# A change to a kernel

A Trainium2 kernel in Tile. Each change is traced through the code before it is run; then its result is given, and at the end why.

## The inputs

From the reference program:

~~~python
D_MODEL = 1024
BATCH = 1
SEQ = 1024
DEPTH = 1
SWA_Q_HEADS = 8
SWA_KV_HEADS = 2
SWA_GROUP = SWA_Q_HEADS // SWA_KV_HEADS
FOX_HEADS = 8
HEAD_DIM = D_MODEL // (SWA_Q_HEADS + FOX_HEADS)
D_SWA = SWA_Q_HEADS * HEAD_DIM
D_SWA_KV = SWA_KV_HEADS * HEAD_DIM
D_FOX = FOX_HEADS * HEAD_DIM
D_MIX = D_SWA + D_FOX
WINDOW = 128
BLOCK = 128
D_FF = 2816
MACARON = 0.5
ALPHA = (2.0 * DEPTH) ** 0.25
BETA = (8.0 * DEPTH) ** -0.25
LN_EPS = 1e-5
RMS_EPS = 1e-6
N_MODS = 9
IN_SPLITS = (D_SWA, D_SWA_KV, D_SWA_KV, D_FOX, D_FOX, D_FOX, FOX_HEADS)
D_IN = D_SWA + 2 * D_SWA_KV + 3 * D_FOX + FOX_HEADS
kernel_name = "hymba_swa_sink_fox_macaron_deepnorm_adaln"
_drawn_inputs = setup_inputs
def setup_inputs(seed: int = 0) -> dict:
    key = jax.random.key(seed)
    ks = jax.random.split(key, 32)
    f32 = jnp.float32
    L, D = DEPTH, D_MODEL
    nrm = lambda k, shape: jax.random.normal(k, shape, f32)
    x = nrm(ks[0], (BATCH, SEQ, D))
    c = nrm(ks[1], (BATCH, D))
    w_ada = nrm(ks[2], (L, D, N_MODS * D)) * (0.5 * D ** -0.5)
    b_ada = nrm(ks[3], (L, N_MODS * D)) * 0.01
    ffn1_w_gate = nrm(ks[4], (L, D, D_FF)) * D ** -0.5
    ffn1_w_up = nrm(ks[5], (L, D, D_FF)) * D ** -0.5
    ffn1_w_down = nrm(ks[6], (L, D_FF, D)) * (BETA * D_FF ** -0.5)
    w_q_a = nrm(ks[7], (L, D, D_SWA)) * D ** -0.5
    w_k_a = nrm(ks[8], (L, D, D_SWA_KV)) * D ** -0.5
    w_v_a = nrm(ks[9], (L, D, D_SWA_KV)) * (BETA * D ** -0.5)
    w_q_b = nrm(ks[10], (L, D, D_FOX)) * D ** -0.5
    w_k_b = nrm(ks[11], (L, D, D_FOX)) * D ** -0.5
    w_v_b = nrm(ks[12], (L, D, D_FOX)) * (BETA * D ** -0.5)
    w_f = nrm(ks[13], (L, D, FOX_HEADS)) * D ** -0.5
    w_in = jnp.concatenate([w_q_a, w_k_a, w_v_a, w_q_b, w_k_b, w_v_b, w_f], axis=-1)
    b_forget = 2.0 + 0.5 * nrm(ks[14], (L, FOX_HEADS))
    swa_sinks = 0.5 * nrm(ks[15], (L, SWA_Q_HEADS))
    grp_gain = 1.0 + 0.02 * nrm(ks[16], (L, D_MIX))
    w_out = nrm(ks[17], (L, D_MIX, D)) * (BETA * D_MIX ** -0.5)
    ffn2_w_gate = nrm(ks[18], (L, D, D_FF)) * D ** -0.5
    ffn2_w_up = nrm(ks[19], (L, D, D_FF)) * D ** -0.5
    ffn2_w_down = nrm(ks[20], (L, D_FF, D)) * (BETA * D_FF ** -0.5)
    ln1_g = 1.0 + 0.02 * nrm(ks[21], (L, D))
    ln1_b = 0.02 * nrm(ks[22], (L, D))
    ln2_g = 1.0 + 0.02 * nrm(ks[23], (L, D))
    ln2_b = 0.02 * nrm(ks[24], (L, D))
    ln3_g = 1.0 + 0.02 * nrm(ks[25], (L, D))
    ln3_b = 0.02 * nrm(ks[26], (L, D))
    return {"x": x, "c": c, "w_ada": w_ada, "b_ada": b_ada,
            "ffn1_w_gate": ffn1_w_gate, "ffn1_w_up": ffn1_w_up, "ffn1_w_down": ffn1_w_down,
            "w_in": w_in, "b_forget": b_forget, "swa_sinks": swa_sinks,
            "grp_gain": grp_gain, "w_out": w_out,
            "ffn2_w_gate": ffn2_w_gate, "ffn2_w_up": ffn2_w_up, "ffn2_w_down": ffn2_w_down,
            "ln1_g": ln1_g, "ln1_b": ln1_b, "ln2_g": ln2_g, "ln2_b": ln2_b,
            "ln3_g": ln3_g, "ln3_b": ln3_b}
def setup_inputs(seed=0):
    import zlib
    import numpy as np
    out = dict(_drawn_inputs(seed))
    spreads = {}
    factors = {'b_ada': 4.163,
     'swa_sinks': 6.107,
     'grp_gain': 16.62,
     'ln2_g': 2.862,
     'ln2_b': 2.816,
     'ln3_g': 7.774,
     'ln3_b': 7.832}
    for name, (base, spread) in spreads.items():
        noise = np.random.default_rng([zlib.crc32(name.encode()), seed]).standard_normal(out[name].shape)
        drawn = base * np.exp(spread * noise) if base else spread * noise
        out[name] = __import__('jax').numpy.asarray(drawn.astype(out[name].dtype))
    for name, factor in factors.items():
        out[name] = (out[name] * factor).astype(out[name].dtype)
    return out
~~~

## The kernel

This version passes the check below.

~~~python
import math
import concourse.bass as bass
import concourse.tile as tile
from concourse import mybir
from concourse._compat import with_exitstack
F32 = mybir.dt.float32
F32R = mybir.dt.float32r
AF = mybir.ActivationFunctionType
ALU = mybir.AluOpType
PSUM = bass.MemoryType.PSUM
DRAM = bass.MemoryType.DRAM
P = 128
D = 1024
S = 1024
HT = 512
KD = D // P
NT = S // P
DFF = 2816
NF = DFF // P
NG = NF // 2
HD = 64
NH = 8
ALPHA = 2.0 ** 0.25
LN_EPS = 1e-5
RMS_EPS = 1e-6
BIG = 1e30
QS = 1.0 / math.sqrt(HD)
NV1 = 5 * HD
NV2 = 5 * HD + NH
TAIL = 4
RING = dict(h=(14, 8192), z=(4, 4096), q=(4, 4096), w=(6, 4096), u=(6, 2048), t=(7, 2048), b=(2, 4096))
BANK = dict(mm=3, o=1, y=2, tp=2)
@with_exitstack
def layer_kernel(ctx, tc, xT, x, c, adaT, adab, wg1, wu1, wd1, wqk, wv1, wv2, bf, sinks,
                 gain, wout, wg2, wu2, wd2, lnrow, lncol, consts, albias, out):
    nc = tc.nc
    V, A, G, T, DMA = nc.vector, nc.scalar, nc.gpsimd, nc.tensor, nc.sync
    sb = ctx.enter_context(tc.tile_pool(name="sb", bufs=1))
    ps = ctx.enter_context(tc.tile_pool(name="ps", bufs=1, space=PSUM))
    dr = ctx.enter_context(tc.tile_pool(name="dr", bufs=1, space=DRAM))
    uid = [0]
    def mk(pool, shape, dt, tag, bufs):
        uid[0] += 1
        return pool.tile(shape, dt, tag=tag, name=f"{tag}_{uid[0]}", bufs=bufs)
    def st(tag, shape, dt=F32):
        assert 4 * math.prod(shape[1:]) <= RING[tag][1], (tag, shape)
        return mk(sb, shape, dt, tag, RING[tag][0])
    def const(shape, name, dt=F32):
        return sb.tile(shape, dt, tag=name, name=name, bufs=1)
    def small(shape, tag, bufs=2):
        return mk(sb, shape, F32, "s_" + tag, bufs)
    def psum(tag):
        return mk(ps, [P, HT], F32, tag, BANK[tag])
    def dram(shape, name, dt=F32):
        return dr.tile(shape, dt, tag=name, name=name, bufs=1)
    ident = const([P, P], "ident")
    upper = const([P, P], "upper")
    cmask = const([P, P], "cmask")
    ones = const([P, P], "ones")
    nhalf = const([P, 8], "nhalf")
    bcol = const([P, 72], "bcol")
    modc = const([P, 72], "modc")
    lnc = const([P, 6, KD], "lnc")
    gaincol = const([P, KD], "gaincol")
    bfb = const([P, NH], "bfb")
    sinkb = const([P, NH], "sinkb")
    nsink = const([P, NH], "nsink")
    def mod(m):
        return modc[:, m * KD:(m + 1) * KD]
    def mod_b(m):
        return bcol[:, m * KD:(m + 1) * KD]
    def split(hi, lo, src):
        A.copy(hi, src)
        V.tensor_tensor(lo, src, hi.bitcast(F32), ALU.subtract)
    def mm3(o, lh, ll, rh, rl, start, stop):
        T.matmul(o, lh, rh, start=start, stop=False)
        T.matmul(o, lh, rl, start=False, stop=False)
        T.matmul(o, ll, rh, start=False, stop=stop)
    def halves(t):
        return [t[:, :HT], t[:, HT:]]
    def htiles():
        return [st("h", [P, 4, HT], F32R) for _ in range(2)]
    silu = st("b", [P, D])
    def ada_mul(w, j):
        m = j // KD
        s = 0.125 if m in (2, 8) else 0.5
        V.tensor_tensor_reduce(w, w, silu, scale=s, scalar=bcol[:, j:j + 1], op0=ALU.mult,
                               op1=ALU.add, accum_out=modc[:, j:j + 1])
    def ada_block(m, d):
        j = m * KD + d
        w = st("q", [P, D])
        DMA.dma_start(w, adaT[j * P:(j + 1) * P, :])
        ada_mul(w, j)
    gate_row = dram([3, KD, P], "gate_row")
    def gate_store(i, m):
        pt = psum("tp")
        T.transpose(pt[:KD, :P], mod(m), ident)
        r = small([32, P], "row", 1)[:KD]
        A.copy(r, pt[:KD, :P])
        DMA.dma_start(gate_row[i], r)
    def gate_load(i):
        g = st("b", [P, D])
        DMA.dma_start(g, gate_row[i].rearrange("a b -> (a b)").partition_broadcast(P))
        return g
    def rows2(i, scale=None):
        rr = st("h", [P, 2, D])
        for q in range(2):
            DMA.dma_start(rr[:, q], lnrow[i + q].partition_broadcast(P))
            if scale is not None:
                G.tensor_scalar(rr[:, q], rr[:, q], scale, None, op0=ALU.mult)
        return [rr[:, 0], rr[:, 1]]
    def ln_stats(src):
        s6 = small([P, 2, 6], "bn", 4)
        V.bn_stats(s6[:, 0], src[:, :HT])
        V.bn_stats(s6[:, 1], src[:, HT:])
        mv = small([P, 2], "mv", 4)
        V.bn_aggr(mv, s6)
        ve = small([P, 1], "ve", 4)
        V.tensor_scalar(ve, mv[:, 1:2], LN_EPS, None, op0=ALU.add)
        rs = small([P, 1], "rs", 4)
        G.tensor_tensor(rs, ve, nhalf[:, :1], ALU.pow)
        return mv, rs
    def ln_norm(src):
        mv, rs = ln_stats(src)
        V.tensor_scalar(src, src, mv[:, 0:1], rs, op0=ALU.subtract, op1=ALU.mult)
    def fold_mod(i, msh, msc, name):
        scc = const([P, KD], name + "_sc")
        shc = const([P, KD], name + "_sh")
        V.tensor_tensor(scc, lnc[:, 2 * i], mod(msc), ALU.mult)
        V.tensor_tensor(shc, lnc[:, 2 * i + 1], mod(msc), ALU.mult)
        V.tensor_tensor(shc, shc, mod(msh), ALU.add)
        return scc, shc
    def ht_chunk(zn, m, d, dst):
        pt = psum("tp")
        for k in range(4):
            T.transpose(pt[:, k * P:(k + 1) * P], zn[k][:, d * P:(d + 1) * P], ident)
        A.activation(dst, pt, AF.Identity, bias=m[1][:, d:d + 1], scale=m[0][:, d:d + 1])
    ANAMES = ("A11", "S1", "A12", "A22", "S2", "S3", "S4")
    aT = [dram([7, NG, P, HT], f"aT{i}") for i in range(2)]
    def a_store(ai, g, a):
        def store(n, src):
            i = ANAMES.index(n)
            DMA.dma_start(aT[ai][i:i + 2, g].rearrange("q p c -> p q c"), src.rearrange("p (q c) -> p q c", q=2))
        (a11, a21), (a12, a22) = halves(a[0]), halves(a[1])
        s = st("q", [P, S])
        s4 = st("q", [P, HT])
        s2, s3 = halves(s)
        G.tensor_tensor(s3, a11, a21, ALU.subtract)
        G.tensor_tensor(a21, a21, a22, ALU.add)
        store("A11", a[0])
        G.tensor_tensor(s2, a21, a11, ALU.subtract)
        store("S2", s)
        store("A12", a[1])
        G.tensor_tensor(s4, a12, s2, ALU.subtract)
        DMA.dma_start(aT[ai][6, g], s4)
    def t_sum(n, hd, ops, d, eng):
        b11, b12 = halves(hd[d])
        b21, b22 = halves(hd[d + 4])
        if n == "T1":
            t = ops["t1", d] = st("t", [P, HT])
            eng.tensor_tensor(t, b12, b11, ALU.subtract)
        elif n == "T3":
            t = b12
            eng.tensor_tensor(t, b22, b12, ALU.subtract)
        elif n == "T2":
            t = b22
            eng.tensor_tensor(t, b22, ops["t1", d], ALU.subtract)
        else:
            t = b21
            eng.tensor_tensor(t, b21, b22, ALU.subtract)
        ops["s" + n, d] = t
    def t_split(n, ops, d):
        if n not in ops:
            ops[n] = htiles()
        split(ops[n][0][:, d], ops[n][1][:, d], ops["s" + n, d])
    ORDER = (1, 6, 2, 7, 5, 3, 4)
    ORDER0 = (1, 2, 5, 3, 6, 7, 4)
    def w_ops(w, c, order=ORDER):
        r = {}
        for i in range(2):
            for k in range(2):
                t = st("u", [P, 4 * P])
                DMA.dma_start(t, w[c + i, :, 4 * k:4 * k + 4, :].rearrange("p a b -> p (a b)"))
                r[i, k] = t
        res = {}
        def put(name, src):
            o = st("w", [P, 2, 4 * P], F32R)
            split(o[:, 0], o[:, 1], src)
            res[name] = o
        s1, s2 = st("t", [P, 4 * P]), st("t", [P, 4 * P])
        src = {1: r[0, 0], 2: r[0, 1], 3: r[0, 1], 4: r[1, 1], 5: s1, 6: s2, 7: r[1, 0]}
        for i in order:
            if i in (5, 6) and 0 not in res:
                res[0] = True
                G.tensor_tensor(s1, r[1, 0], r[1, 1], ALU.add)
                G.tensor_tensor(s2, s1, r[0, 0], ALU.subtract)
            if i == 7:
                G.tensor_tensor(r[1, 0], r[0, 0], r[1, 0], ALU.subtract)
            if i == 3:
                G.tensor_tensor(r[0, 1], r[0, 1], s2, ALU.subtract)
            put(i, src[i])
        return res
    BOP = {1: "B11", 2: "B21", 3: "B22", 4: "T4", 5: "T1", 6: "T2", 7: "T3"}
    BANKS = "y mm y o mm y mm".split()
    def product(i, wo, ops, bank):
        p = psum(bank)
        w, (bh, bl) = wo[i], ops[BOP[i]]
        for d in range(4):
            ds = slice(d * P, (d + 1) * P)
            mm3(p, w[:, 0, ds], w[:, 1, ds], bh[:, d], bl[:, d], d == 0, d == 3)
        return p
    def seven(wo, ops, use, order=ORDER):
        p = {}
        def pr(*need):
            for i in order[len(p):]:
                if all(j in p for j in need):
                    break
                p[i] = product(i, wo, ops, BANKS[len(p)])
            return p[need[0]]
        p1 = st("t", [P, HT])
        A.copy(p1, pr(1))
        if order[1] == 2:
            c11 = st("t", [P, HT])
            V.tensor_tensor(c11, pr(2), p1, ALU.add)
            use(0, 0, c11)
        u2 = st("t", [P, HT])
        V.tensor_tensor(u2, pr(6), p1, ALU.add)
        if order[1] != 2:
            V.tensor_tensor(p1, pr(2), p1, ALU.add)
            use(0, 0, p1)
        u3 = st("t", [P, HT])
        V.tensor_tensor(u3, pr(7), u2, ALU.add)
        V.tensor_tensor(u2, pr(5), u2, ALU.add)
        c22 = st("t", [P, HT])
        V.tensor_tensor(c22, pr(5), u3, ALU.add)
        use(1, 1, c22)
        V.tensor_tensor(u2, pr(3), u2, ALU.add)
        use(0, 1, u2)
        V.tensor_tensor(u3, pr(4), u3, ALU.add)
        use(1, 0, u3)
    def gu_group(g, wg, wu, ops, wo_g, ai, after_g, order):
        a = [st("z", [P, S]) for _ in range(2)]
        def use_gate(j, hf, t):
            s = halves(a[j])[hf]
            A.activation(s, t, AF.Tanh, scale=0.5)
            V.scalar_tensor_tensor(s, s, 1.0, t, op0=ALU.add, op1=ALU.mult)
        def use_up(j, hf, t):
            s = halves(a[j])[hf]
            V.tensor_tensor(s, s, t, ALU.mult)
        wo_u = w_ops(wu, 2 * g, order)
        seven(wo_g, ops, use_gate, order)
        nxt = after_g()
        seven(wo_u, ops, use_up, order)
        a_store(ai, g, a)
        return nxt
    def gate_up(wg, wu, ops, ai, g0, wo, order, hook=None):
        for g in range(g0, NG):
            wo = gu_group(g, wg, wu, ops, wo, ai, (lambda: w_ops(wg, 2 * g + 2)) if g + 1 < NG else (lambda: None),
                          order if g == g0 else ORDER)
            if hook:
                hook(g)
    DOWN = (("A11", "B11"), ("A12", "B21"), ("S4", "B22"), ("S2", "T2"), ("S1", "T1"), ("S3", "T3"), ("A22", "T4"))
    PBANKS = ("y y mm mm", "mm o y y", "mm mm mm o")
    def down(ai, wd, gate, alpha, load, steps_a, tail=TAIL):
        cols = [slice(0, HT), slice(HT, D)]
        raw = {}
        mixed = {}
        sums = {}
        def home(kind, g):
            if g < 8:
                if g % 4 == 0:
                    raw[kind, g // 4] = st("h", [P, 4, HT])
                t = raw[kind, g // 4][:, g % 4]
            else:
                if g not in mixed:
                    mixed[g] = st("h", [P, 4, HT])
                t = mixed[g][:, ("B11", "B21", "B22", "B12").index(kind)]
            i, j = int(kind[1]) - 1, int(kind[2]) - 1
            DMA.dma_start(t, wd[(2 * g + i) * P:(2 * g + i + 1) * P, cols[j]])
            raw[kind, 0, g] = t
            return t
        def weight(kind, g):
            if kind in ("B11", "B21", "B22"):
                return home(kind, g)
            if kind == "T2":
                b12 = home("B12", g)
                b11, b21, b22 = (raw[k, 0, g] for k in ("B11", "B21", "B22"))
                G.tensor_tensor(b11, b12, b11, ALU.subtract)
                t = st("t", [P, HT])
                V.tensor_tensor(t, b22, b11, ALU.subtract)
                G.tensor_tensor(b21, t, b21, ALU.subtract)
                return t
            if kind == "T1":
                b12 = raw["B12", 0, g]
                G.tensor_tensor(b12, raw["B22", 0, g], b12, ALU.subtract)
            return raw[{"T1": "B11", "T3": "B12", "T4": "B21"}[kind], 0, g]
        def operands(an, bn, g, ring):
            if ring == "h":
                t = st("h", [P, 2, 2, HT], F32R)
                a, w = t[:, 0], t[:, 1]
            else:
                a, w = (st(q, [P, 2, HT], F32R) for q in (ring[0], ring[-1]))
            r = st("u", [P, HT])
            DMA.dma_start(r, aT[ai][ANAMES.index(an), g])
            split(a[:, 0], a[:, 1], r)
            split(w[:, 0], w[:, 1], weight(bn, g))
            return a, w
        def stash():
            return st("h", [P, 4, HT])
        def add_to(xt, k, n, s):
            y = xt[k][:, cols[n]]
            G.tensor_tensor(s, s, gate[:, cols[n]], ALU.mult)
            V.scalar_tensor_tensor(y, y, alpha, s, op0=ALU.mult, op1=ALU.add)
        def late_c12(k):
            V.tensor_tensor(x3[:, k], x3[:, k], u4[:, k], ALU.add)
            add_to(xs[0], k, 1, x3[:, k])
        todo = []
        xs = []
        for i, (an, bn) in enumerate(DOWN):
            banks = [psum(q) for q in PBANKS[i % 3].split()]
            def mul(a, w, g, k):
                mm3(banks[k], a[:, 0, k * P:(k + 1) * P], a[:, 1, k * P:(k + 1) * P], w[:, 0], w[:, 1],
                    g == 0, g == NG - 1)
            tl = tail if i == 6 else 1
            for g in range(NG - tl):
                a, w = operands(an, bn, g, "zw" if i < 4 else "w" if i < 5 or g % 2 else "h")
                for k in range(4):
                    mul(a, w, g, k)
                if (i, g) in ((0, 6), (4, 0)):
                    xs.append(load(i // 4))
                if todo:
                    for f in todo.pop(0):
                        f()
            aw = [operands(an, bn, g, "h" if i == 6 else "w") for g in range(NG - tl, NG)]
            if i in (0, 1, 2, 4):
                new = stash()
                if i == 0:
                    x1 = new
                elif i == 1:
                    x2 = new
                elif i == 2:
                    x3 = new
                else:
                    u4 = new
            for k in range(4):
                for j in range(tl):
                    mul(*aw[j], NG - tl + j, k)
                b = banks[k]
                if i in (0, 2):
                    A.copy(new[:, k], b)
                elif i in (1, 4):
                    V.tensor_tensor(new[:, k], x1[:, k], b, ALU.add)
                elif i == 3:
                    V.tensor_tensor(x1[:, k], x1[:, k], b, ALU.add)
                elif i == 5:
                    V.tensor_tensor(u4[:, k], u4[:, k], b, ALU.add)
                    V.tensor_tensor(x1[:, k], x1[:, k], b, ALU.add)
                else:
                    s = xs[1][k][:, cols[0]]
                    V.tensor_tensor(b, b, gate[:, cols[0]], ALU.mult)
                    V.tensor_tensor(s, s, b, ALU.subtract)
            if i == 1:
                todo = [[lambda k=k: add_to(xs[0], k, 0, x2[:, k])] for k in range(4)]
            elif i == 4:
                todo = [[lambda k=k: late_c12(k)] for k in range(4)] + steps_a(xs[0])
            elif i == 5:
                z = [[lambda k=k, n=n: add_to(xs[1], k, n, (x1, u4)[n][:, k])] for n in range(2) for k in range(4)]
                for j in range(8):
                    if j < len(todo):
                        todo[j] = z[j] + todo[j]
                    else:
                        todo.append(z[j])
        while todo:
            for f in todo.pop(0):
                f()
        return xs[1]
    for n in range(2):
        cs = slice(n * HT, (n + 1) * HT)
        DMA.dma_start(silu[:, cs], c[0, cs].partition_broadcast(P))
        th = st("t", [P, HT])
        A.activation(th, silu[:, cs], AF.Tanh, scale=0.5)
        V.scalar_tensor_tensor(silu[:, cs], th, 1.0, silu[:, cs], op0=ALU.add, op1=ALU.mult)
    DMA.dma_start(bcol, adab)
    for m in (1, 4, 7, 2, 5, 8):
        V.tensor_scalar(mod_b(m), mod_b(m), 1.0, 0.25 if m in (2, 8) else 1.0, op0=ALU.add, op1=ALU.mult)
    def weight_std(w, c, tag):
        res = []
        full = None if tag == "t" else [st(tag, [P, KD, P], F32R) for _ in range(2)]
        for k in range(2):
            r = st("u", [P, 4, P])
            DMA.dma_start(r, w[c, :, 4 * k:4 * k + 4, :])
            if full:
                hi, lo = (f[:, 4 * k:4 * k + 4] for f in full)
            else:
                hi, lo = (st(tag, [P, 4, P], F32R) for _ in range(2))
            split(hi, lo, r)
            res += [(hi[:, d], lo[:, d]) for d in range(4)]
        return res
    def start_ffn1():
        ops = {}
        hd = []
        blk = {}
        w0 = w1 = None
        p0 = [[psum("mm"), psum("mm")], [psum("mm"), psum("o")]]
        p1 = [[psum("y"), psum("y")], [psum("tp"), psum("tp")]]
        for d in range(KD):
            w = st("h", [P, 2, D])
            for m in range(2):
                j = m * KD + d
                DMA.dma_start(w[:, m], adaT[j * P:(j + 1) * P, :])
                ada_mul(w[:, m], j)
            t = st("z" if d < 4 else "q", [P, S])
            hd.append(t)
            DMA.dma_start(t, xT[d * P:(d + 1) * P, :])
            if d == 0:
                w0 = [weight_std(wg1, 0, "w"), weight_std(wu1, 0, "w")]
            G.tensor_scalar(t, t, modc[:, KD + d:KD + d + 1], modc[:, d:d + 1], op0=ALU.mult, op1=ALU.add)
            if d % 4 == 0:
                for hf in range(2):
                    blk[d // 4, hf] = htiles()
            for hf in range(2):
                hi, lo = blk[d // 4, hf]
                split(hi[:, d % 4], lo[:, d % 4], halves(t)[hf])
            if d == 0:
                w1 = [weight_std(wg1, 1, "w"), weight_std(wu1, 1, "t")]
            for w, p in ((w0, p0), (w1, p1)):
                for q in range(2):
                    for hf in range(2):
                        hi, lo = blk[d // 4, hf]
                        mm3(p[q][hf], w[q][d][0], w[q][d][1], hi[:, d % 4], lo[:, d % 4], d == 0, d == KD - 1)
            if d >= 4:
                for n in ("T1", "T3", "T2", "T4"):
                    t_sum(n, hd, ops, d - 4, G)
                for n in ("T1", "T2"):
                    t_split(n, ops, d - 4)
        ops["B11"], ops["B21"], ops["B22"] = blk[0, 0], blk[1, 0], blk[1, 1]
        for n in ("T3", "T4"):
            for d in range(4):
                t_split(n, ops, d)
        wo = w_ops(wg1, 2)
        a = [st("z", [P, S]) for _ in range(2)]
        for j, p in enumerate((p0, p1)):
            for hf in range(2):
                t = halves(a[j])[hf]
                A.activation(t, p[0][hf], AF.Tanh, scale=0.5)
                V.scalar_tensor_tensor(t, t, 1.0, p[0][hf], op0=ALU.add, op1=ALU.mult)
                V.tensor_tensor(t, t, p[1][hf], ALU.mult)
        a_store(0, 0, a)
        return ops, wo
    ops1, wo1 = start_ffn1()
    DMA.dma_start(ident, consts[0])
    DMA.dma_start(upper, consts[1])
    DMA.dma_start(cmask, consts[2])
    DMA.dma_start(lnc, lncol)
    DMA.dma_start(gaincol, gain)
    DMA.dma_start(bfb, bf[0].partition_broadcast(P))
    DMA.dma_start(sinkb, sinks[0].partition_broadcast(P))
    V.memset(ones, 1.0)
    V.memset(nhalf, -0.5)
    V.tensor_scalar(nsink, sinkb, -1.0, None, op0=ALU.mult)
    rest = [(m, d) for m in range(2, 9) for d in range(KD)]
    def hook1(g):
        for _ in range(6):
            if rest:
                m, d = rest.pop(0)
                ada_block(m, d)
                if d == KD - 1 and m in (2, 5, 8):
                    gate_store((2, 5, 8).index(m), m)
    gate_up(wg1, wu1, ops1, 0, 1, wo1, ORDER, hook1)
    xpark = [dram([S, D], f"xpark{i}") for i in range(2)]
    def tok(t):
        return slice(t * P, (t + 1) * P)
    def load_x1(hf):
        r = []
        for k in range(4):
            zt = st("qz"[hf], [P, D])
            DMA.dma_start(zt, x[tok(hf * 4 + k), :])
            r.append(zt)
        return r
    def affine(zt, rows):
        V.tensor_tensor(zt, zt, rows[0], ALU.mult)
        V.tensor_tensor(zt, zt, rows[1], ALU.add)
    def ln_steps(zt, hf, m, park, dst, split_to, rows=None):
        def norm(k):
            ln_norm(zt[k])
            if rows is None:
                keep(k)
        def keep(k):
            if rows is not None:
                affine(zt[k], rows)
            DMA.dma_start(park[tok(hf * 4 + k), :], zt[k])
        def chunk(d):
            t = dst(d)
            ht_chunk(zt, m, d, t)
            split_to(d, t)
        r = [lambda k=k: norm(k) for k in range(4)] + [lambda d=d: chunk(d) for d in range(KD)]
        return r if rows is None else r + [lambda k=k: keep(k) for k in range(4)]
    def run_all(steps):
        for s in steps:
            s()
    h2 = {0: [], 1: []}
    def h2_split(hf):
        def f(d, t):
            if d % 4 == 0:
                h2[hf].append(htiles())
            hi, lo = h2[hf][d // 4]
            if d % 2:
                A.copy(hi[:, d % 4], t)
            else:
                V.tensor_copy(hi[:, d % 4], t)
            V.tensor_tensor(lo[:, d % 4], t, hi[:, d % 4].bitcast(F32), ALU.subtract)
        return f
    def h2c(hf, d):
        hi, lo = h2[hf][d // 4]
        return hi[:, d % 4], lo[:, d % 4]
    def t_tile(d):
        return st("t", [P, HT])
    mod2 = fold_mod(0, 3, 4, "m2")
    r1 = []
    def steps1(z):
        r1.extend(rows2(0, ALPHA))
        s = ln_steps(z, 0, mod2, xpark[0], t_tile, h2_split(0), r1)
        return [[f] for f in s[:4]] + [[]] * 3 + [[f] for f in s[4:]]
    xb = down(0, wd1, gate_load(0), ALPHA, load_x1,
              steps1)
    vd = dram([10, S, P], "vd")
    fz = const([P, NT, NH], "fz")
    def wv_load(src, ncol):
        r = []
        for d0, nk in ((0, 3), (3, 3), (6, 2)):
            w = st("h", [P, 2, nk, ncol], F32R)
            for k in range(nk):
                s = st("u", [P, ncol])
                DMA.dma_start(s, src[:, d0 + k, :])
                split(w[:, 0, k], w[:, 1, k], s)
                r.append((w[:, 0, k], w[:, 1, k]))
        return r
    wva = wv_load(wv1, NV1)
    wvb = wv_load(wv2, NV2)
    run_all(ln_steps(xb, 1, mod2, xpark[0], t_tile, h2_split(1), r1))
    for hf in range(2):
        for pz, (w, ncol) in enumerate(((wva, NV1), (wvb, NV2))):
            for k in range(4):
                t = hf * 4 + k
                p = psum("mm")
                for d in range(KD):
                    hi, lo = h2c(hf, d)
                    mm3(p[:, :ncol], hi[:, k * P:(k + 1) * P], lo[:, k * P:(k + 1) * P],
                        w[d][0], w[d][1], d == 0, d == KD - 1)
                vs = st("w", [P, 5, P], F32R)
                pv = p[:, :5 * HD].rearrange("p (h c) -> p h c", h=5)
                A.copy(vs[:, :, :HD], pv)
                V.tensor_tensor(vs[:, :, HD:], pv, vs[:, :, :HD].bitcast(F32), ALU.subtract)
                DMA.dma_start(vd[pz * 5:pz * 5 + 5, tok(t), :].rearrange("h t c -> t h c"), vs.bitcast(F32))
                if pz:
                    V.tensor_tensor(fz[:, t], p[:, 5 * HD:NV2], bfb, ALU.add)
    fa, fw, fl = (st("t", [P, NT, NH]) for _ in range(3))
    def flat(t):
        return t.rearrange("p a b -> p (a b)")
    V.scalar_tensor_tensor(fa, fz, -1.0, fz, op0=ALU.mult, op1=ALU.max)
    A.activation(fa, fa, AF.Exp, scale=-1.0)
    V.tensor_scalar(fw, fa, 1.0, None, op0=ALU.add)
    A.activation(fl, fw, AF.Ln)
    V.scalar_tensor_tensor(fa, fw, -1.0, fa, op0=ALU.add, op1=ALU.subtract)
    V.reciprocal(fw, fw)
    V.tensor_tensor(fa, fa, fw, ALU.mult)
    V.tensor_tensor(fl, fl, fa, ALU.subtract)
    V.tensor_scalar(fz, fz, 0.0, None, op0=ALU.min)
    V.tensor_tensor(fl, fz, fl, ALU.subtract)
    pc = psum("tp")
    T.matmul(pc[:, :64], upper, flat(fl), start=True, stop=True)
    V.tensor_copy(flat(fw), pc[:, :64])
    pc = psum("tp")
    T.matmul(pc[:, :64], ones, flat(fl), start=True, stop=True)
    V.tensor_copy(flat(fz), pc[:, :64])
    for t in range(1, NT):
        V.tensor_tensor(fw[:, t], fw[:, t], fz[:, t - 1], ALU.add)
        if t + 1 < NT:
            V.tensor_tensor(fz[:, t], fz[:, t], fz[:, t - 1], ALU.add)
    pc = psum("tp")
    T.transpose(pc[:64, :P], flat(fw), ident)
    cum_sb = st("t", [64, P])
    A.copy(cum_sb, pc[:64, :P])
    cum_d = dram([NT, NH, P], "cum_d")
    DMA.dma_start(cum_d.rearrange("a b c -> (a b) c"), cum_sb)
    qkd = [dram([2, P, S], f"qkd{i}") for i in range(13)]
    order = [4, 0, 1, 2, 3, 5, 9, 6, 10, 7, 11, 8, 12]
    wpre = []
    def proj():
        if not wpre:
            wpre.append(weight_std(wqk, order[0], "w"))
        ci = order.pop(0)
        if order:
            wpre.append(weight_std(wqk, order[0], "w"))
        w = wpre.pop(0)
        isq = ci < 4 or 5 <= ci < 9
        for hf in range(2):
            p = psum("y")
            for d in range(KD):
                bh, bl = h2c(hf, d)
                mm3(p, w[d][0], w[d][1], bh, bl, d == 0, d == KD - 1)
            s = st("w", [P, 2, HT], F32R)
            if isq:
                A.mul(s[:, 0], p, -QS)
                V.scalar_tensor_tensor(s[:, 1], p, -QS, s[:, 0].bitcast(F32), op0=ALU.mult, op1=ALU.subtract)
            else:
                A.copy(s[:, 0], p)
                V.tensor_tensor(s[:, 1], p, s[:, 0].bitcast(F32), ALU.subtract)
            DMA.dma_start(qkd[ci][:, :, hf * HT:(hf + 1) * HT].rearrange("q p c -> p q c"), s.bitcast(F32))
    def q_stack(ci, e, tag):
        s = st(tag, [P, S], F32R)
        for q in range(2):
            DMA.dma_start(s[q * HD:(q + 1) * HD].bitcast(F32), qkd[ci][q, e * HD:(e + 1) * HD, :])
        return s
    def k_stack(ci, e, tag):
        r = []
        for q in range(2):
            s = st(tag, [P, S], F32R)
            for i in range(2):
                DMA.dma_start(s[i * HD:(i + 1) * HD].bitcast(F32), qkd[ci][q, e * HD:(e + 1) * HD, :])
            r.append(s)
        return r
    def v_load(h0):
        v = st("h", [P, NT, 2, P], F32R)
        for e in range(2):
            DMA.dma_start(v[:, :, e].bitcast(F32), vd[h0 + e].rearrange("(t p) c -> p t c", p=P))
        return v
    rd_d = [dram([n, NT, P], f"rd{i}") for i, n in enumerate((4, 4, 2, 2, 2, 2))]
    ond = [dram([P, S], f"ond{i}") for i in range(8)]
    def recip_rows(den, n, dst):
        V.reciprocal(den, den)
        pt = psum("tp")
        T.transpose(pt[:n, :P], den, ident)
        r = small([32, P], "row", 1)[:n]
        A.copy(r, pt[:n, :P])
        DMA.dma_start(dst.rearrange("a b c -> (a b) c"), r)
    def normalise(on, src, ssq, rt):
        for e in range(2):
            DMA.dma_start(rt[e * HD:(e + 1) * HD, :],
                          src[e].rearrange("a b -> (a b)").partition_broadcast(HD))
        V.tensor_tensor(on, on, rt, ALU.mult)
        G.tensor_tensor(rt, on, on, ALU.mult)
        G.tensor_tensor(ssq, ssq, rt, ALU.add)
    def grp_rstd(ssq, name):
        r = const([P, NT], name)
        pt = psum("tp")
        for t in range(NT):
            T.matmul(pt[:, t:t + 1], ssq[:, tok(t)], ones[:, :1], start=True, stop=True)
        V.tensor_scalar(r, pt[:, :NT], 1.0 / 512, RMS_EPS, op0=ALU.mult, op1=ALU.add)
        G.tensor_tensor(r, r, nhalf[:, :NT], ALU.pow)
        return r
    def half_rows(e):
        return slice(e * HD, (e + 1) * HD), slice((1 - e) * HD, (2 - e) * HD)
    for _ in range(5):
        proj()
    va = v_load(8)
    ssq_a = st("b", [P, S])
    G.memset(ssq_a, 0.0)
    def swa_group(g):
        if g == 0:
            ks = k_stack(4, g, "z")
            qs = [q_stack(2 * g + hh // 2, hh % 2, "zzqq"[hh]) for hh in range(4)]
        else:
            ks = k_stack(4, g, "q")
            qs = [q_stack(2 * g + hh // 2, hh % 2, "z") for hh in range(4)]
        ab = st("b", [P, 4, 256])
        DMA.dma_start(ab, albias[4 * g:4 * g + 4].rearrange("h p k -> p h k"))
        on = st("h", [P, 2, S])
        mneg = small([P, 4, NT], "mneg")
        den = small([P, 4, NT], "den4")
        spt = None
        for i in range(NT):
            if i % 2 == 0:
                spt = st("h", [P, 2, 4, 256])
            sp = spt[:, i % 2]
            k0 = max(i - 1, 0) * P
            c0 = P if i == 0 else 0
            w = 256 - c0
            for hp in range(2):
                pp = psum("mm")
                for e in range(2):
                    o = pp[:, e * 256:(e + 1) * 256]
                    q = qs[2 * hp + e][:, tok(i)]
                    T.matmul(o, q, ks[0][:, k0:k0 + 256], start=True, stop=False)
                    T.matmul(o, q, ks[1][:, k0:k0 + 256], start=False, stop=True)
                for e in range(2):
                    hh = 2 * hp + e
                    V.tensor_tensor_reduce(sp[:, hh, c0:], pp[:, e * 256:e * 256 + w], ab[:, hh, c0:], scale=1.0,
                                           scalar=nsink[:, 4 * g + hh:4 * g + hh + 1], op0=ALU.add, op1=ALU.min,
                                           accum_out=mneg[:, hh, i:i + 1])
                    A.activation(sp[:, hh, c0:], sp[:, hh, c0:], AF.Exp, bias=mneg[:, hh, i:i + 1], scale=-1.0,
                                 accum_out=den[:, hh, i:i + 1])
            po = psum("o")
            js = [1] if i == 0 else [0, 1]
            for jj in js:
                pt = psum("tp")
                for hh in range(4):
                    T.transpose(pt[:, tok(hh)], sp[:, hh, jj * P:(jj + 1) * P], ident)
                ph, pl = st("t", [P, HT], F32R), st("t", [P, HT], F32R)
                split(ph, pl, pt)
                vt = va[:, i - 1 + jj, g]
                T.matmul(po, vt, ph, start=jj == js[0], stop=False)
                T.matmul(po, vt, pl, start=False, stop=jj == 1)
            t = st("t", [P, 2, P])
            pv = po.rearrange("p (b e c) -> p b e c", b=2, e=2)
            for e in range(2):
                own, oth = half_rows(e)
                A.copy(t[own], pv[oth, :, e])
                V.tensor_tensor(on[own, :, tok(i)], pv[own, :, e], t[own], ALU.add)
        es = small([P, 4, NT], "es")
        for hh in range(4):
            A.activation(es[:, hh], mneg[:, hh], AF.Exp, bias=sinkb[:, 4 * g + hh:4 * g + hh + 1], scale=1.0)
        V.tensor_tensor(den, den, es, ALU.add)
        recip_rows(flat(den), 4 * NT, rd_d[g])
        rt = st("h", [P, 2, S])
        for pp in range(2):
            normalise(on[:, pp], rd_d[g][2 * pp:2 * pp + 2], ssq_a, rt[:, pp])
            DMA.dma_start(ond[2 * g + pp], on[:, pp])
    def fox_pair(pr, ssq, keep):
        vp = v_load(2 * pr)
        onr = st("h", [P, 2, S])
        on, rt = onr[:, 0], onr[:, 1]
        den = small([P, 2, NT], "den2")
        for e in range(2):
            own, oth = half_rows(e)
            ring = "zq"[e]
            qs = q_stack(5 + pr, e, ring)
            ks = k_stack(9 + pr, e, ring)
            cb = st(ring, [P, S])
            DMA.dma_start(cb.rearrange("p (a b) -> p a b", a=NT), cum_d[:, 2 * pr + e, :].partition_broadcast(P))
            for q0 in (4, 0):
                if q0:
                    sa, sc = st("h", [P, 2, S]), st("h", [P, 2, S])
                    sps = {7: sa[:, 0], 6: sa[:, 1], 5: sc[:, 0], 4: sc[:, 1]}
                else:
                    sa = st("h", [P, 4, HT])
                    sps = {i: sa[:, i] for i in range(4)}
                for i in range(q0 + 3, q0 - 1, -1):
                    V.tensor_tensor(cb[:, tok(i)], cb[:, tok(i)], cmask, ALU.add)
                    L = (i + 1) * P
                    if L <= 512:
                        segs = [(0, L)]
                    elif L == 640:
                        segs = [(0, 384), (384, 256)]
                    else:
                        segs = [(0, 512), (512, L - 512)]
                    sp = sps[i]
                    m = None
                    for k0, w in segs:
                        pp = psum("mm")
                        wm = max(w, 256)
                        q = qs[:, tok(i)]
                        T.matmul(pp[:, :wm], q, ks[0][:, k0:k0 + wm], start=True, stop=False)
                        T.matmul(pp[:, :wm], q, ks[1][:, k0:k0 + wm], start=False, stop=True)
                        mn = small([P, 1], "mneg1", 8)
                        V.tensor_tensor_reduce(sp[:, k0:k0 + w], pp[:, :w], cb[:, k0:k0 + w], scale=1.0,
                                               scalar=3e38 if m is None else m, op0=ALU.add, op1=ALU.min,
                                               accum_out=mn)
                        m = mn
                    A.activation(sp[:, :L], sp[:, :L], AF.Exp, bias=m, scale=-1.0, accum_out=den[:, e, i:i + 1])
                po = psum("o")
                for j in range(q0 + 4):
                    i0 = max(j, q0)
                    c0 = (i0 - q0) * P
                    pt = psum("tp")
                    for i in range(i0, q0 + 4):
                        T.transpose(pt[:, tok(i - q0)], sps[i][:, tok(j)], ident)
                    ph, pl = st("t", [P, HT], F32R), st("t", [P, HT], F32R)
                    split(ph[:, c0:], pl[:, c0:], pt[:, c0:])
                    vt = vp[:, j, e]
                    T.matmul(po[:, c0:], vt, ph[:, c0:], start=j == 0, stop=False)
                    T.matmul(po[:, c0:], vt, pl[:, c0:], start=False, stop=j == q0 + 3)
                t = st("t", [P, HT])
                A.copy(t[own], po[oth])
                V.tensor_tensor(on[own, q0 * P:q0 * P + HT], po[own], t[own], ALU.add)
        recip_rows(flat(den), 2 * NT, rd_d[2 + pr])
        normalise(on, rd_d[2 + pr], ssq, rt)
        if keep:
            return on
        DMA.dma_start(ond[4 + pr], on)
    swa_group(0)
    swa_group(1)
    ssq_b = st("b", [P, S])
    G.memset(ssq_b, 0.0)
    for _ in range(4):
        proj()
    rA = grp_rstd(ssq_a, "rA")
    fox_pair(0, ssq_b, False)
    for _ in range(2):
        proj()
    fox_pair(1, ssq_b, False)
    for _ in range(2):
        proj()
    fox_pair(2, ssq_b, False)
    g2b = gate_load(1)
    def load_o(pair, src=None):
        o = st("h", [P, 2, S], F32R)
        if src is None:
            for n in range(2):
                r = st("u", [P, HT])
                DMA.dma_start(r, ond[pair][:, n * HT:(n + 1) * HT])
                split(o[:, 0, n * HT:(n + 1) * HT], o[:, 1, n * HT:(n + 1) * HT], r)
        else:
            split(o[:, 0], o[:, 1], src)
        return o
    def out_w(k, n):
        cs = slice(n * HT, (n + 1) * HT)
        r = st("u", [P, HT])
        DMA.dma_start(r, wout[k * P:(k + 1) * P, cs])
        V.scalar_tensor_tensor(r, r, gaincol[:, k:k + 1], g2b[:, cs], op0=ALU.mult, op1=ALU.mult)
        w = st("w", [P, 2, HT], F32R)
        split(w[:, 0], w[:, 1], r)
        return w
    def out_unit(os, ws, rst, t, n):
        p = psum("y")
        for j in range(4):
            mm3(p, os[j][:, 0, tok(t)], os[j][:, 1, tok(t)], ws[j][:, 0], ws[j][:, 1], j == 0, j == 3)
        zs = z2[t][:, n * HT:(n + 1) * HT]
        V.scalar_tensor_tensor(zs, p, rst[:, t:t + 1], zs, op0=ALU.mult, op1=ALU.add)
    oa = [load_o(pr) for pr in range(4)]
    z2 = []
    for t in range(0, NT, 2):
        zz = st("h", [P, 2, D])
        for q in range(2):
            DMA.dma_start(zz[:, q], xpark[0][tok(t + q), :])
            z2.append(zz[:, q])
    on_last = fox_pair(3, ssq_b, True)
    for n in range(2):
        ws = [out_w(k, n) for k in range(4)]
        for t in range(NT):
            out_unit(oa, ws, rA, t, n)
    rB = grp_rstd(ssq_b, "rB")
    ob = [load_o(4 + pr) for pr in range(3)] + [load_o(7, on_last)]
    mod3 = fold_mod(1, 6, 7, "m3")
    hd = []
    ops2 = {}
    def h3_dst(hf):
        def f(d):
            if hf == 0:
                hd.append(st("z" if d < 4 else "q", [P, S]))
            return halves(hd[d])[hf]
        return f
    def h3_split(hf):
        def f(d, t):
            n = "B%d%d" % (d // 4 + 1, hf + 1)
            if n == "B12":
                return
            if d % 4 == 0:
                ops2[n] = htiles()
            split(ops2[n][0][:, d % 4], ops2[n][1][:, d % 4], t)
        return f
    ws = [out_w(4 + k, 0) for k in range(4)]
    for t in range(NT):
        out_unit(ob, ws, rB, t, 0)
    ws = [out_w(4 + k, 1) for k in range(4)]
    for k in range(4):
        out_unit(ob, ws, rB, k, 1)
    run_all(ln_steps(z2[:4], 0, mod3, xpark[1], h3_dst(0), h3_split(0)))
    for k in range(4):
        out_unit(ob, ws, rB, 4 + k, 1)
    wo2 = w_ops(wg2, 0, ORDER0)
    steps = ln_steps(z2[4:], 1, mod3, xpark[1], h3_dst(1), h3_split(1))
    run_all(steps[:8])
    for d in range(4):
        t_sum("T1", hd, ops2, d, V if d % 2 else G)
        t_split("T1", ops2, d)
    run_all(steps[8:])
    for d in range(4):
        t_sum("T3", hd, ops2, d, G)
        t_sum("T2", hd, ops2, d, V)
        t_split("T2", ops2, d)
        t_sum("T4", hd, ops2, d, G)
    for n in ("T3", "T4"):
        for d in range(4):
            t_split(n, ops2, d)
    gate_up(wg2, wu2, ops2, 1, 0, wo2, ORDER0)
    r2 = []
    def load_x2(hf):
        if not r2:
            r2.extend(rows2(2, ALPHA))
        zs = [st("qz"[hf], [P, D]) for _ in range(4)]
        for k in range(4):
            DMA.dma_start(zs[k], xpark[1][tok(hf * 4 + k), :])
            affine(zs[k], r2)
        return zs
    r3 = []
    def final(zt, hf):
        def f(k):
            if not r3:
                r3.extend(rows2(4))
            mv, rs = ln_stats(zt[k])
            nb = small([P, 1], "nb")
            V.scalar_tensor_tensor(nb, mv[:, 0:1], -1.0, rs, op0=ALU.mult, op1=ALU.mult)
            last = (hf, k) == (1, 3)
            for n in range(2):
                cs = slice(n * HT, (n + 1) * HT)
                y = zt[k][:, cs]
                A.activation(y, y, AF.Identity, bias=nb, scale=rs)
                V.tensor_tensor(y, y, r3[0][:, cs], ALU.mult)
                (V if last else G).tensor_tensor(y, y, r3[1][:, cs], ALU.add)
                if last:
                    DMA.dma_start(out[tok(hf * 4 + k), cs], y)
            if not last:
                DMA.dma_start(out[tok(hf * 4 + k), :], zt[k])
        return [lambda k=k: f(k) for k in range(4)]
    xb = down(1, wd2, gate_load(2), 1.0, load_x2, lambda z: [[f] for f in final(z, 0)], 6)
    run_all(final(xb, 1))
def _layout(inp):
    import numpy as np
    g = {k: np.asarray(v) for k, v in inp.items()}
    ca = np.ascontiguousarray
    def kxm(w):
        n = w.shape[1] // P
        return ca(w.reshape(KD, P, n, P).transpose(2, 1, 0, 3))
    def col(v):
        return ca(v.reshape(-1, P).T)
    w_in = g["w_in"][0]
    o = {}
    o["xT"] = ca(g["x"][0].T)
    o["x"] = ca(g["x"][0])
    o["c"] = ca(g["c"])
    o["adaT"] = ca(g["w_ada"][0].T)
    o["adab"] = col(g["b_ada"][0])
    o["wg1"], o["wu1"], o["wd1"] = kxm(g["ffn1_w_gate"][0]), kxm(g["ffn1_w_up"][0]), ca(g["ffn1_w_down"][0])
    o["wqk"] = kxm(np.concatenate([w_in[:, 0:640], w_in[:, 768:1792]], axis=1))
    vb, va, f = w_in[:, 1792:2304], w_in[:, 640:768], w_in[:, 2304:2312]
    o["wv1"] = ca(vb[:, :NV1].reshape(KD, P, NV1).transpose(1, 0, 2))
    o["wv2"] = ca(np.concatenate([vb[:, NV1:], va, f], axis=1).reshape(KD, P, NV2).transpose(1, 0, 2))
    o["bf"], o["sinks"] = ca(g["b_forget"]), ca(g["swa_sinks"])
    o["gain"] = col(g["grp_gain"][0])
    o["wout"] = ca(g["w_out"][0])
    o["wg2"], o["wu2"], o["wd2"] = kxm(g["ffn2_w_gate"][0]), kxm(g["ffn2_w_up"][0]), ca(g["ffn2_w_down"][0])
    ln = [g[k][0] for k in ("ln1_g", "ln1_b", "ln2_g", "ln2_b", "ln3_g", "ln3_b")]
    o["lnrow"] = ca(np.stack(ln))
    o["lncol"] = ca(np.stack([col(v) for v in ln], axis=1))
    r = np.arange(P)
    f32 = np.float32
    o["consts"] = np.stack([np.eye(P, dtype=f32), (r[:, None] <= r[None, :]).astype(f32),
                            np.where(r[None, :] > r[:, None], f32(BIG), f32(0)).astype(f32)])
    kp = np.arange(2 * P) - P
    dist = r[:, None] - kp[None, :]
    slopes = np.exp2(-np.arange(1, NH + 1, dtype=f32))
    bias = slopes[:, None, None] * dist.astype(f32)
    o["albias"] = ca(np.where((dist >= 0) & (dist < P), bias, f32(BIG)).astype(f32))
    return o
def kernel(**inputs):
    import concourse.bacc as _bacc
    from concourse.bass_utils import run_bass_kernel_spmd as _run
    arrays = _layout(inputs)
    nc = _bacc.Bacc("TRN2", target_bir_lowering=False, num_devices=1)
    args = [nc.dram_tensor("in_" + k, a.shape, mybir.dt.from_np(a.dtype), kind="ExternalInput").ap()
            for k, a in arrays.items()]
    args.append(nc.dram_tensor("out_0", (S, D), F32, kind="ExternalOutput").ap())
    with tile.TileContext(nc) as tc:
        layer_kernel(tc, *args)
    r = _run(nc, [{"in_" + k: a for k, a in arrays.items()}], core_ids=[0])
    return r.results[0]["out_0"].reshape(1, S, D)
~~~

## The check

Each version is built for the chip and then run in the instruction-level simulator with its race detector on. The run must end, and the outputs must be finite and agree with the reference within bounds. A version can fail by a data race, a semaphore race, a deadlock, NaN or inf, wrong values, a read of memory that it has not written, or a refusal by the build. The simulator fills memory that was never written with NaN and refuses most reads of bytes that still belong to an earlier tile. Tile gives a tile its slot at its first write; tiles of one tag take their slots in the order in which the code first writes them, while other ready work may be reordered; a deadlock over slots is found when the kernel is built.

## Change 1, to the kernel above

~~~diff
--- before.py
+++ after.py
@@ -142,8 +142,8 @@
             i = ANAMES.index(n)
             DMA.dma_start(aT[ai][i:i + 2, g].rearrange("q p c -> p q c"), src.rearrange("p (q c) -> p q c", q=2))
         (a11, a21), (a12, a22) = halves(a[0]), halves(a[1])
-        s = st("q", [P, S])
-        s4 = st("q", [P, HT])
+        s = st("b", [P, S])
+        s4 = st("t", [P, HT])
         s2, s3 = halves(s)
         G.tensor_tensor(s3, a11, a21, ALU.subtract)
         G.tensor_tensor(a21, a21, a22, ALU.add)
@@ -238,7 +238,7 @@
         use(0, 1, u2)
         V.tensor_tensor(u3, pr(4), u3, ALU.add)
         use(1, 0, u3)
-    def gu_group(g, wg, wu, ops, wo_g, ai, after_g, order):
+    def gu_group(g, wg, wu, ops, wo_g, ai, after_g, order, prev):
         a = [st("z", [P, S]) for _ in range(2)]
         def use_gate(j, hf, t):
             s = halves(a[j])[hf]
@@ -249,16 +249,18 @@
             V.tensor_tensor(s, s, t, ALU.mult)
         wo_u = w_ops(wu, 2 * g, order)
         seven(wo_g, ops, use_gate, order)
+        if prev:
+            a_store(ai, g - 1, prev)
         nxt = after_g()
         seven(wo_u, ops, use_up, order)
-        a_store(ai, g, a)
-        return nxt
-    def gate_up(wg, wu, ops, ai, g0, wo, order, hook=None):
+        return nxt, a
+    def gate_up(wg, wu, ops, ai, g0, wo, order, hook=None, a=None):
         for g in range(g0, NG):
-            wo = gu_group(g, wg, wu, ops, wo, ai, (lambda: w_ops(wg, 2 * g + 2)) if g + 1 < NG else (lambda: None),
-                          order if g == g0 else ORDER)
+            wo, a = gu_group(g, wg, wu, ops, wo, ai, (lambda: w_ops(wg, 2 * g + 2)) if g + 1 < NG else (lambda: None),
+                             order if g == g0 else ORDER, a)
             if hook:
                 hook(g)
+        a_store(ai, NG - 1, a)
     DOWN = (("A11", "B11"), ("A12", "B21"), ("S4", "B22"), ("S2", "T2"), ("S1", "T1"), ("S3", "T3"), ("A22", "T4"))
     PBANKS = ("y y mm mm", "mm o y y", "mm mm mm o")
     def down(ai, wd, gate, alpha, load, steps_a, tail=TAIL):
@@ -445,9 +447,8 @@
                 A.activation(t, p[0][hf], AF.Tanh, scale=0.5)
                 V.scalar_tensor_tensor(t, t, 1.0, p[0][hf], op0=ALU.add, op1=ALU.mult)
                 V.tensor_tensor(t, t, p[1][hf], ALU.mult)
-        a_store(0, 0, a)
-        return ops, wo
-    ops1, wo1 = start_ffn1()
+        return ops, wo, a
+    ops1, wo1, a1 = start_ffn1()
     DMA.dma_start(ident, consts[0])
     DMA.dma_start(upper, consts[1])
     DMA.dma_start(cmask, consts[2])
@@ -459,14 +460,17 @@
     V.memset(nhalf, -0.5)
     V.tensor_scalar(nsink, sinkb, -1.0, None, op0=ALU.mult)
     rest = [(m, d) for m in range(2, 9) for d in range(KD)]
+    rows_due = []
     def hook1(g):
+        while rows_due:
+            gate_store(*rows_due.pop(0))
         for _ in range(6):
             if rest:
                 m, d = rest.pop(0)
                 ada_block(m, d)
                 if d == KD - 1 and m in (2, 5, 8):
-                    gate_store((2, 5, 8).index(m), m)
-    gate_up(wg1, wu1, ops1, 0, 1, wo1, ORDER, hook1)
+                    rows_due.append(((2, 5, 8).index(m), m))
+    gate_up(wg1, wu1, ops1, 0, 1, wo1, ORDER, hook1, a1)
     xpark = [dram([S, D], f"xpark{i}") for i in range(2)]
     def tok(t):
         return slice(t * P, (t + 1) * P)
~~~

### Trace

1. The diff, in order.
   - `a_store`: `s` moves from tag `q` to tag `b` (2 slots of 4096 bytes), and `s4` moves from `q` to `t` (7 slots of 2048).
   - `gu_group`: gains `prev`. It stores group g-1 between the gate `seven` and `after_g()`, and returns `nxt, a`.
   - `gate_up`: carries `a` from trip to trip and stores group `NG - 1` after the loop.
   - `start_ffn1`: no longer stores group 0 but returns `a`, which becomes `a1`.
   - `hook1`: `gate_store` calls go through a list `rows_due`, emptied at the head of each call. The `gate_up` call passes `a1`.

2. Sizes. `s` is [P, 1024] fp32, 4096 bytes, and the `b` ring allows 4096. `s4` is [P, 512], 2048 bytes, and `t` allows 2048. The assertion in `st` holds for both, and no ring grows. The operands remain SBUF tiles on GpSimd and DMA, which is legal.

3. Can the `b` ring deadlock? `silu` is a `b` tile and is read by every `ada_mul` until the last hook, so only one slot is left for each `s`. Two readings of the allocator exist: strict rotation, or any free slot. Under strict rotation the second `s` would wait for `silu`. The unchanged part of the code decides. Its order is `ssq_a`, `ab` of group 0, `ab` of group 1, `ssq_b`, and `ssq_a` is still needed by `normalise` in `swa_group(1)`. Under rotation `ab` of group 1 would want the slot of `ssq_a` and never get it, yet that version builds. So any free slot serves. Then s(0), s(1), and so on take the one free slot in turn, each freed by its "S2" store and by the subtraction into `s4`. Neither waits on a later `b` tile.

4. `b` after the first FFN. `a_store(0, 10)` comes after `hook1(10)`, the last user of `silu`. `gate_load(0)` then needs one slot and gets one. In the second FFN, the last readers of `ssq_b` (`grp_rstd`) and of `g2b` (`out_w(4 + k, 1)`) are issued before `gate_up(wg2, ...)`, so both slots come free. `gate_load(2)` follows the last store. No cycle.

5. The `t` ring at `s4`. `seven` has first written p1, u2, u3 and c22, and all their `use` calls precede the store. s1 and s2 of `w_ops(wu, ...)` are read by puts issued earlier. For group 1 the four `t` tiles of `weight_std(wu1, 1, "t")` had their last matmul inside the d loop. `s4` waits only for earlier work, and its own reader is one DMA.

6. The `z` ring of 4. At trip g, `a` of g-1 (2 tiles) and `a` of g (2 tiles) make 4. At g=1, `a1` holds two; the others were hd[0..1] or hd[2..3], whose t_sum and t_split calls are already issued. At g=2, the new pair needs the slots of group 0, released by the `a_store` issued in trip 1 after the gate `seven`. Within trip 2, `use_gate` writes first, and that store does not depend on it. The last trip, g=10, stores 9 inside and 10 after the loop. Closed.

7. Indices and coverage. First FFN: g0=1 with `prev=a1`, so trip 1 stores g-1=0, trip 2 stores 1, trip 10 stores 9, and the tail stores 10. Second FFN: g0=0 with `a=None`, so trip 0 skips, trips 1 to 10 store 0 to 9, and the tail stores 10. Every `aT[ai][:, g]` is written before `down` reads it. The in-place `a21` update happens once per group, after `use_up` of that group. The lambda over `g` is called within its own trip. Closed.

8. DMA and GpSimd ordering. The Trainium skill's page on DMA says that two DMAs on one engine are not ordered without the completion semaphore. The tile dependencies cover the stores of `a[0]`, `s` and `s4` against the later reuse of their slots, since these are ordinary tiles and no critical section is involved. No race appears here.

9. `rows_due`, run by hand. `rest` has 7 × 8 = 56 entries; the index of (m, d) is (m-2)*8 + d. Hook calls run for g = 1 to 10, and call g takes indices 6(g-1) to 6(g-1)+5.
   - (2,7) is index 7, taken in call 2. `rows_due` gets (0,2), and call 3 pops it and runs `gate_store(0, 2)`.
   - (5,7) is index 31, taken in call 6 (30 to 35). Call 7 runs `gate_store(1, 5)`.
   - (8,7) is index 55. Call 9 takes 48 to 53, and call 10 takes 54 and 55, then appends (2,8).

10. Is there a call that pops (2,8)? `while rows_due:` stands at the head of `hook1`, and in call 10 it runs before the append, with an empty list. `for g in range(g0, NG)` ends at g = 10. After `gate_up(wg1, ..., hook1, a1)` the next line is `xpark = [...]`, and `rows_due` is not named again. `gate_store(2, 8)` is therefore never issued. Before the change it ran in call 10 directly.

11. Who else writes `gate_row[2]`? `gate_row = dram([3, KD, P], "gate_row")` is written only by `DMA.dma_start(gate_row[i], r)` in `gate_store`. With i in (0, 1), row 2 stays unwritten. The modulation values of m=8 do exist in `modc`, but they never reach DRAM.

12. The reader. `xb = down(1, wd2, gate_load(2), 1.0, ...)` copies `gate_row[2]` to all 128 partitions. Never-written memory is filled with NaN, so row 2, the source of this copy, is NaN. The copy itself has a defined source inside an allocated tile whose first two rows were written, with no earlier tile's bytes involved. The first arithmetic use of `g` is `G.tensor_tensor(s, s, gate[:, cols[n]], ALU.mult)` in `add_to`.

13. The other gates. `gate_load(0)` and `gate_load(1)` read rows stored in calls 3 and 7, well before their loads in code order, and the DRAM tile carries the dependency. They are sound.

14. Weighing. The slot changes and the delayed stores close in steps 3 to 7. The dropped `gate_store(2, 8)` is certain on every schedule. Its cause is a read of unwritten DRAM, and in this simulator such bytes carry NaN, so the forecast is that NaN is found at the gate load or at its first use. A report worded as an unwritten read is the close alternative.

Verdict before the run: it produces NaN or inf (chance of passing: 2 in 100).

### Result

The version produced NaN or inf.

~~~text
NonfiniteError: gate_row_76 has 131072 nan elements, 100%
~~~

## Trying a fix

Step 10 found this fault: `gate_store(2, 8)` is appended in the last hook call and never issued. The 131072 elements of `gate_row_76` are the 128 × 1024 view that `gate_load(2)` broadcasts in step 12; 100% NaN matches an entirely unwritten row 2.

~~~diff
--- before.py
+++ after.py
@@ -472,4 +472,6 @@
                     rows_due.append(((2, 5, 8).index(m), m))
     gate_up(wg1, wu1, ops1, 0, 1, wo1, ORDER, hook1, a1)
+    while rows_due:
+        gate_store(*rows_due.pop(0))
     xpark = [dram([S, D], f"xpark{i}") for i in range(2)]
     def tok(t):
~~~

After the last hook the list holds exactly (2, 8), so the new loop writes row 2 once, with `modc` complete and before any gate is loaded. It takes one `tp` bank and the `row` slot, both held only by earlier finished work, and no new slot size. The delayed stores and the `b` and `t` slots close in steps 3 to 7. A fault hidden after `gate_load(2)` is the remaining risk, and it looks small. Chance of passing: 94 in 100.

The patched version passed the check.

The patched version passed, which confirms that the missing store of row 2 was the fault and that the moved `b` and `t` tiles and the delayed stores hold under this check; it was not run on a chip. The patch cures the fault: the row is written before `gate_load(2)` reads it. It gives up no part of the change, since the first two rows still wait for the next hook call.

## Why change 1 failed

The rule that decides the case is that every row must be stored before it is loaded. It comes from the code; the NaN fill comes from the check. Before the change, `hook1` called `gate_store` in the same call that took the last block of its modulation, so no row could be left over when the calls ended.

The fault would be there on a chip too (not run): the gate would be whatever DRAM held there, not the modulation m=8.

The trace in hindsight. The forecast was right. Steps 9 and 10 decided it, and they hold: the hand count of `rest` down to the tenth call, and the append that follows the last pop. The doubt in step 14, NaN or a report of an unwritten read, is settled by the message, which reports NaN. The patched version keeps the `b` and `t` slot moves and the delayed `a_store`, and its pass supports steps 3 to 7 for the simulator and the build only.

To carry over. When a change defers work to the next call of a hook, count the calls to the last one and check that something drains the list after it, before the first reader of that data.
